# A change to a kernel

A Trainium2 kernel in raw Bass. Each change is traced through the code before it is run; then its result is given, and at the end why.

## The inputs

From the reference program:

~~~python
D_MODEL = 1024
BATCH = 1
SEQ = 256
DEPTH = 2
CHUNK = 64
N_MIXERS = 2
HEAD_SIZE = 64
N_HEADS = D_MODEL // HEAD_SIZE
D_FF = 4 * D_MODEL
CONV_WIDTH = 3
D_DECAY_LORA = 64
D_AAA_LORA = 64
D_MV_LORA = 32
D_GATE_LORA = 160
N_CONV_LAYERS = (DEPTH + 1) // 2
N_RWKV_LAYERS = DEPTH // 2
N_VRES = max(N_RWKV_LAYERS - 1, 0)
N_MOD = 6
NORM_EPS = 1e-6
GN_EPS = 64e-5
Q_BLOCK = 128
HEAD_DIM = 64
A_HEADS = D_MODEL // HEAD_DIM
A_KV_HEADS = 4
IDX_HEADS = 8
IDX_DIM = 64
TOPK_MAX = 256
B_HEADS = D_MODEL // HEAD_DIM
D_FF_2 = 4 * D_MODEL
ROPE_THETA = 10000.0
EPS = 1e-6
N_A = DEPTH // 2
N_B = DEPTH - N_A
A_Q = A_HEADS * HEAD_DIM
A_KV = A_KV_HEADS * HEAD_DIM
A_QI = IDX_HEADS * IDX_DIM
A_IN = A_Q + 2 * A_KV + A_QI + IDX_DIM + IDX_HEADS
A_SPLITS = [A_Q, A_Q + A_KV, A_Q + 2 * A_KV, A_Q + 2 * A_KV + A_QI, A_Q + 2 * A_KV + A_QI + IDX_DIM]
B_QK = B_HEADS * HEAD_DIM
B_KV_IN = 2 * B_QK + B_HEADS
_drawn_inputs = setup_inputs
def setup_inputs(seed=0):
    out = dict(first_inputs(seed))
    for name, value in second_inputs(seed + 1).items():
        if name != "x":
            out[name + "_2"] = value
    return out
def setup_inputs(seed=0):
    import zlib
    import numpy as np
    out = dict(_drawn_inputs(seed))
    spreads = {}
    factors = {'rw_w1': 6.603,
     'rw_w2': 5.769,
     'rw_a0': 2.797,
     'rw_a1': 3.127,
     'rw_a2': 2.884,
     'rw_ln_w': 2.964,
     'rw_ln_b': 4.306,
     'g_kv_2': 29.45,
     'g_attn_b_2': 28.976,
     'g_mlp_2': 4.816,
     'g_final_2': 30.468}
    for name, (base, spread) in spreads.items():
        noise = np.random.default_rng([zlib.crc32(name.encode()), seed]).standard_normal(out[name].shape)
        drawn = base * np.exp(spread * noise) if base else spread * noise
        out[name] = __import__('jax').numpy.asarray(drawn.astype(out[name].dtype))
    for name, factor in factors.items():
        out[name] = (out[name] * factor).astype(out[name].dtype)
    return out
~~~

## The kernel

This version passes the check below. Parts that the changes do not touch are left out, as marked.

~~~python
import itertools
from contextlib import ExitStack
import concourse.bass as bass
import numpy as np
from concourse import mybir
ALU = mybir.AluOpType
ACT = mybir.ActivationFunctionType
F32 = mybir.dt.float32
F32R = mybir.dt.float32r
AX_X = mybir.AxisListType.X
P = 128
SEQ = 256
# ... lines 13 to 17 left out
HD = 64
HEADS = D // HD
PAIRS = HEADS // 2
SLOTS = PAIRS // 2
CHUNK = 64
CHUNKS = SEQ // CHUNK
UC = 256
# ... lines 25 to 29 left out
DECAY = float(np.exp(-0.5))
# ... lines 31 to 34 left out
VEC_ADA_B, VEC_NORM_G, VEC_CONV_W, VEC_MU = 0, 96, 128, 152
VEC_W0, VEC_A0, VEC_KK, VEC_KA, VEC_RK, VEC_LNW, VEC_LNB = 200, 208, 216, 224, 232, 240, 248
VEC_C, VEC_FINAL, VEC_GA, VEC_GKV, VEC_GB, VEC_GMLP, VEC_GFIN = 256, 264, 272, 280, 288, 296, 312
N_VEC = 320
# ... lines 39 to 45 stand in the diff
for _part in CONST_PARTS:
    _at = CONST_AT[-1]
    for _name, _n in _part:
        CONST_COLS[_name] = (_at, _at + _n)
# ... lines 50 to 52 left out
def constant_table():
    t = np.zeros((P, N_CONST), np.float32)
    def put(name, a):
        lo, hi = CONST_COLS[name]
        t[:, lo:hi] = np.asarray(a, np.float32).reshape(P, hi - lo)
    i = np.arange(P)
    same_head = (i[:, None] // HD) == (i[None, :] // HD)
    put("ident", np.eye(P))
    put("mean", np.full((P, P), 1.0 / D))
    put("ones", np.ones((P, P)))
    put("head_ones", same_head)
    put("head_mean", same_head / HD)
    rot = np.zeros((P, P))
    for m in range(P):
        d = m % HD
# ... lines 68 to 75 stand in the diff
    pos = np.arange(SEQ)
    put("resets", np.broadcast_to(pos % CHUNK != 0, (P, SEQ)))
    inv = np.float32(1.0) / (np.float32(10000.0) ** (np.arange(0, HD, 2, dtype=np.float32) / np.float32(HD)))
    ang = inv.astype(np.float32)[:, None] * pos.astype(np.float32)[None, :]
    put("cos", np.tile(np.cos(ang), (4, 1)))
    put("sin", np.tile(np.sin(ang), (4, 1)))
    tok = np.arange(QT)[None, :, None] * P + i[:, None, None]
    packed = lambda a: np.concatenate([a[:, 0, 0:P], a[:, 1, :]], 1)
    put("admit", packed(np.where(pos[None, None, :] < (tok // CHUNK + 1) * CHUNK, 0.0, NEG)))
    put("causal", packed(np.where(pos[None, None, :] <= tok, 0.0, NEG)))
    return t
def build(nc, A, out):
    with ExitStack() as ctx:
        sems = {}
        def sem(name):
            if name not in sems:
                sems[name] = ctx.enter_context(nc.semaphore(name))
            return sems[name]
# ... lines 94 to 101 left out
        def new(name, shape, dt=F32):
            return at(name, shape, here(4 * int(np.prod(shape[1:]))), dt)
# ... lines 104 to 116 left out
        z_hi, z_lo = (at(n, FM, o, F32R) for n, o in zip(("z_hi", "z_lo"), act_off[2:]))
# ... lines 118 to 126 left out
        const = [at(f"const{i}", [P, n], o) for i, (n, o) in enumerate(zip(part_cols, const_off))]
# ... lines 128 to 135 left out
        rstd = new("rstd", [P, 3, SEQ])
        c_rep = new("c_rep", [P, KT, 32])
        def c_(name):
            lo, hi = CONST_COLS[name]
# ... lines 140 to 146 stand in the diff
        KEYS = (P, SEQ)
        QUERY = (slice(0, P), slice(P, PACK))
        HALF = D // 2
# ... lines 150 to 189 left out
        PACKED = [P, 2, CHUNKS, CHUNK]
        DOUBLE = [P, 2, CHUNKS, 2 * CHUNK]
        next_at = [0, 0]
        def pair_new(name, shape, dt=F32):
            off = act_off[0] + next_at[0]
            next_at[0] += 4 * int(np.prod(shape[1:]))
            assert next_at[0] <= 4 * FMB
            return at(name, shape, off)
        def scratch_new(name, shape):
            off = scr_off + next_at[1]
            next_at[1] += 4 * int(np.prod(shape[1:]))
            assert next_at[1] <= 26 * 1024
            return at(name, shape, off)
        v_tok, inv_t, bk_tok = [], [], []
        for i in range(2):
            v_tok.append(pair_new(f"v_tok{i}", PACKED))
            inv_t.append(pair_new(f"inv_t{i}", PACKED))
            bk_tok.append(pair_new(f"bk_tok{i}", [P, 2, 2, CHUNKS, CHUNK]))
        nb_t, nk_t = ([pair_new(f"{n}{i}", DOUBLE) for i in range(2)] for n in ("nb_t", "nk_t"))
        ar = [scratch_new("ar0", DOUBLE)]
        b_fm, k_fm = (scratch_new(n, PACKED) for n in ("b_fm", "k_fm"))
# ... lines 211 to 217 stand in the diff
        t1 = at("t1", PACKED, rstd_off)
        y_wkv, g_wkv = tmp, sq
        q_fm = at("q_fm", FM, r_off[0])
# ... lines 221 to 249 left out
        acc_first = ctx.enter_context(nc.psum_tensor("acc_first", [P, 2, 2, SEQ], F32))
        acc = [acc_first[:, i, :, :] for i in range(2)] + [ctx.enter_context(nc.psum_tensor(f"acc{i}", [P, 2, SEQ], F32)) for i in (2, 3)]
        gram_first = acc_first[:, :, :, :].rearrange("p m a s -> p m (a s)").rearrange("p m (c q) -> p m c q", c=CHUNKS)
        un_pair = ctx.enter_context(nc.psum_tensor("un", [P, 2, 2, SEQ], F32))
        side_pair = ctx.enter_context(nc.psum_tensor("side", [P, 2, 2, SEQ], F32))
        un = [un_pair[:, i, :, :] for i in range(2)]
        stat_ps, misc = side_pair[:, 0, :, :], side_pair[:, 1, :, :]
# ... lines 257 to 260 left out
        GROUP_PE = {**{s: {("t1", 3, 1): ("bonus", s - 2), ("dx", 3, 1): ("var", s - 2)} for s in (2, 3)},
                    4: {0: ("bonus", 2), 2: ("var", 2), 7: ("bonus", 3)}}
        GROUP_ACT = {**{s: {("t1", 2, 0): (("square", s - 2),), ("t1", 4, 0): (("shift", s - 2),),
                            ("t1", 4, 1): (("ln", s - 2), ("exp", s - 2), ("square_root", s - 2))} for s in (2, 3)},
# ... lines 265 to 278 left out
        def cols(w, c0, n=UC, r0=0):
# ... lines 280 to 345 left out
        inv_of = [inv_t[2], inv_t[0], inv_t[1], at("inv_t3", PACKED, r_off[4] + 6 * 1024)]
# ... lines 347 to 397 left out
        def raw_tile(t):
            return (acc[0], acc[1], stat_ps, misc)[t][:, 0, :] if t < 4 else acc[2 + t % 2][:, (t - 4) // 2, :]
        def turned_tile(t):
            return acc[t % 4][:, t // 4, :]
        ADA_SETS = 12
        ADA_PIECES = 4
# ... lines 404 to 423 left out
        WEIGHED_AT = dict(zip((0, 1, 2, 3, 4, 5, 6, 7, 18, 19, 20, 21, 22, 23, 24, 26, 27, 28, 29, 30, 31, 32, 33, 34, 35, 36, 37, 38), [k for k in ADA_LOADS if is_weighed(k)]))
# ... lines 425 to 438 left out
        def ada_sums(s):
            return un[0] if s in (1, LAST_SET) else misc
        def ada_turns(s):
            return un[0][:, 0, :] if s == LAST_SET else stat_ps[:, s % 2, :]
        WKV_LEVELS = range(1, 6)
        wkv_prepare = [("vt", 0, 0), ("t1", 1, 0), ("t1", 1, 1), ("gk", 0, 0), ("dx", 1, 0), ("tok", 0, 0), ("dx", 1, 1),
                       ("t1", 2, 0), ("tok", 0, 1), ("t1", 2, 1), ("dx", 2, 0), ("nk", 0, 0), ("dx", 2, 1)]
        for j in (3, 4):
            wkv_prepare += [("t1", j, 0), ("t1", j, 1), ("dx", j, 0), ("dx", j, 1)]
# ... lines 448 to 454 stand in the diff
            return m.rearrange("p (b two s) -> p b two s", two=2, s=1 << j)
        def early(m, j):
            return joined(m, j)[:, :, 0, :]
        def late(m, j):
            return joined(m, j)[:, :, 1, :]
        def wkv_steps(slot):
            if slot == 0:
                yield from ((step, 0, j, q) for step, j, q in (NEXT_GRAM, NEXT_START, NEXT_NB))
            if slot == SLOTS:
                yield from ((step, slot - 1, j, q) for step, j, q in wkv_chain)
                return
            for n, (step, j, q) in enumerate(wkv_prepare + LAST_STEPS[min(slot, 1)]):
                of_next = step in ("gb", "start", "nb")
                if slot + of_next < SLOTS:
                    yield step, slot + of_next, j, q
                if slot:
                    yield from ((step, slot - 1, c, 0) for (step, c, _), after in zip(wkv_chain, WKV_CHAIN_AFTER) if after == n)
        def step_key(slot, n, step, j, q):
            return n if slot == SLOTS else (step, j, q)
        HEAD = (slice(0, HD), slice(HD, P))
        def pair_banks(b, p):
            if b == 0 and p == 1:
                return acc[2], acc[3]
            return (acc[0], acc[1]) if p < (PAIRS_BESIDE if b else A_BESIDE) else (un[0], un[1])
        four_banks = (acc[3], acc[2], acc[3], un[0])
        def two_pairs(b, at_=0):
            return flat(b)[:, at_:at_ + P].rearrange("p (q s) -> p q s", q=2)
        def half_bank(b, at_):
            return flat(b)[:, 2 * P * at_:2 * P * (at_ + 1)].rearrange("p (c q) -> p c q", c=CHUNKS)
# ... lines 484 to 490 left out
        def _(sp):
            def load_unit(u):
                if u >= NSTAGE:
                    sp.wait_ge(lo_made, 2 * (u - NSTAGE + 1))
                if u == BESIDE_SLOT[0] + NSTAGE:
                    sp.wait_ge(sem("y_done"), CHUNKS)
                if u == BESIDE_SLOT[1] + NSTAGE:
                    sp.wait_ge(sem("y_done"), CHUNKS * 3)
# ... lines 499 to 519 left out
            for u in range(NU):
                if u == U_MLP[0] + 8:
                    sp.dma_start(const[1][:], A["const_table"][:, CONST_AT[1]:CONST_AT[2]]).then_inc(sem("const_mid_in"), 16)
                    sp.wait_ge(sem("x_ready"), x_done(N_MLP0))
                    for (lo, hi, _), name in zip(LORA_COLS, ("rw_w1", "rw_a1", "rw_g1")):
# ... lines 525 to 540 left out
                if u == U_F:
                    sp.wait_ge(sem("x_ready"), x_done(N_MLP2))
                    sp.dma_start(b_f[:], A["b_f_2"].unsqueeze(0).to_broadcast([P // HEADS, HEADS])).then_inc(bf_loaded, 16)
# ... lines 544 to 563 left out
            sem(n) for n in ("lora1_scaled", "lora1_done", "lora1_out", "lora1_turned", "lora2_done", "lora2_out"))
        xx_ready, mix_ready, mix_hi, mix_lo = (sem(n) for n in ("xx_ready", "mix_ready", "mix_hi", "mix_lo"))
        ka_mixed, kk0_ready, kksq_ready, ss_done, ss_ready, ss_root = (sem(n) for n in ("ka_mixed", "kk0_ready", "kksq_ready", "ss_done", "ss_ready", "ss_root"))
        cum_ready, exp_ready, built = (sem(n) for n in ("cum_ready", "exp_ready", "built"))
# ... lines 568 to 574 stand in the diff
        rk_ready, ycsq_ready, gn_var_done, gv_root, bonus_done, bonus_ready, bonus_shifted, bonus_gated, weighed, scaled, group_done, last_done = (
            sem(n) for n in ("rk_ready", "ycsq_ready", "gn_var_done", "gv_root", "bonus_done", "bonus_ready", "bonus_shifted",
                             "bonus_gated", "weighed", "scaled", "group_done", "last_done"))
        rot_done, rope_done, ki_copied, cos_done, kdup_ready = (sem(n) for n in ("rot_done", "rope_done", "ki_copied", "cos_done", "kdup_ready"))
# ... lines 579 to 586 left out
        def _(pool):
            G = nc.gpsimd
            chain = sem("pool_chain")
            count = [0]
            def link(ins):
                count[0] += 1
                ins.then_inc(chain, 1)
                pool.wait_ge(chain, count[0])
            pool.wait_ge(sem("lora1_loaded"), 16 * 3)
            pool.wait_ge(ada_summed, len(WEIGHED_SETS))
            for lo, hi, which in LORA_COLS:
                mu = vecT[:, VEC_MU + 8 * which:VEC_MU + 8 * which + 8].unsqueeze(2).to_broadcast([P, KT, hi - lo])
                G.tensor_tensor(lora1_mu[:, :, lo:hi], lora1[:, :, lo:hi], mu, ALU.mult).then_inc(lora1_scaled, 1)
            for m in range(KT):
                pool.wait_ge(mix_hi, m + 1)
                G.tensor_tensor(h_lo[:, m, :], mixf[:, m % 4, :], h_hi[:, m, :].bitcast(F32), ALU.subtract).then_inc(mix_lo, 1)
# ... lines 603 to 606 left out
            def build_bk(s):
                pool.wait_ge(sem("rw_ready"), s + 1)
                pool.wait_ge(sem("exp_ready"), 2 * s + 2)
                pool.wait_ge(tok_done, s)
                pool.wait_ge(gk_done, s)
                t = slice(2 * s, 2 * s + 2)
                G.tensor_tensor(b_fm[:].rearrange("p q c s -> p (q c s)"), rw_a[:, t, :].rearrange("p q s -> p (q s)"),
                                w_inv[:].rearrange("p q s -> p (q s)"), ALU.mult)
                G.tensor_tensor(k_fm[:].rearrange("p q c s -> p (q c s)"), rw_k[:, t, :].rearrange("p q s -> p (q s)"),
                                w_inv[:].rearrange("p q s -> p (q s)"), ALU.mult)
            def build_ar(s):
                if s == 2:
                    pool.wait_ge(lo_made, 2 * (BESIDE_SLOT[1] + 1))
                if s == 3:
                    pool.wait_ge(y_done, CHUNKS)
                t = slice(2 * s, 2 * s + 2)
                m, nkk, wc = packed(ar[SLOT_AR[s]][:]), in_chunks(rw_kk[:, t, :]), in_chunks(w_cum[:])
                G.tensor_copy(m[:, :, 0:1], nkk[:, :, 0:1])
                G.tensor_tensor(m[:, :, 1:CHUNK], nkk[:, :, 1:CHUNK], wc[:, :, 0:CHUNK - 1], ALU.mult)
                link(G.tensor_tensor(m[:, :, CHUNK:2 * CHUNK], in_chunks(rw_r[:, t, :]), wc, ALU.mult))
                G.engine_nop().then_inc(built, 1)
# ... lines 628 to 637 stand in the diff
                pool.wait_ge(y_out, CHUNKS * (j + 1))
                t = slice(*GN_GROUPS[j])
                G.tensor_tensor(rw_k[:, t, :], y_wkv[:, t, :], rw_k[:, t, :], ALU.mult).then_inc(weighed, 1)
            def group_gate(j):
                pool.wait_ge(bonus_shifted, j + 1)
                t = slice(*GN_GROUPS[j])
                G.tensor_tensor(rw_v[:, t, :], rw_v[:, t, :], g_wkv[:, t, :], ALU.mult).then_inc(bonus_gated, 1)
            def group_add(j):
                pool.wait_ge(scaled, j + 1)
                pool.wait_ge(bonus_gated, j + 1)
                t = slice(*GN_GROUPS[j])
# ... lines 649 to 674 stand in the diff
            group_add(2)
            group_weigh(3)
            pool.wait_ge(const_b_in, 16)
            pool.wait_ge(tables_made, 1)
            for r in range(N_ROPE):
# ... lines 680 to 683 left out
                G.tensor_tensor(rope_c[:, 0:n, :], rope_in[r % 2][:, 0:n, :], cos_root.unsqueeze(1).to_broadcast([P, n, SEQ]), ALU.mult)\
                    .then_inc(sem("cos_done"), 1)
                if r in (ROPE_K, ROPE_Q, ROPE_Q + 1):
# ... lines 687 to 689 left out
                    for s in range(2):
                        pool.wait_ge(hi_made, 2 * u + s + 1)
                        for kt in range(KT // 2 * s, KT // 2 * (s + 1)):
                            ins = G.tensor_tensor(w_lo[u % 2][:, kt, :], stage[u % NSTAGE][:, kt, :], w_hi[u % 2][:, kt, :].bitcast(F32), ALU.subtract)
                        ins.then_inc(lo_made, 1)
            pool.wait_ge(sem("cumk_ready"), 8)
            for p in range(PAIRS):
                if p >= 2:
                    pool.wait_ge(logits_read, PAIRS + p - 1)
                for qt in range(QT):
                    ins = G.tensor_tensor(pair_bias[p % 2][:, :, QUERY[qt]], causal[:, QUERY[qt]].unsqueeze(1).to_broadcast([P, 2, KEYS[qt]]),
# ... lines 701 to 703 left out
        def _(act):
            A_ = nc.scalar.activation
            def split_half(u, s):
# ... lines 707 to 714 left out
                if u == U_F:
                    A_(four_of(w_hi[u % 2], half), four_times(stage[u % NSTAGE], half), ACT.Copy).then_inc(hi_made, 1)
                    return
                A_(w_hi[u % 2][:, half, 0:n], stage[u % NSTAGE][:, half, 0:n], ACT.Copy).then_inc(hi_made, 1)
# ... lines 719 to 723 left out
            def link(ins):
                count[0] += 1
                ins.then_inc(chain, 1)
                act.wait_ge(chain, count[0])
# ... lines 728 to 746 left out
            def scale_high(n, a):
                if n in TURNED:
                    act.wait_ge(rms_ready, QT * n + a + 1)
                    A_(x_piece(xs_of(n), a, 1), x_piece(x, a, 1), ACT.Copy, scale=rms[:, a:a + 1]).then_inc(xs_high_made, 1)
# ... lines 751 to 788 left out
            def tiles_high(n, tiles, dst, gain_):
                for t in tiles:
# ... lines 791 to 795 left out
                    A_(dst[:, t, :], raw_tile(t), ACT.Copy, scale=gain_[:, t:t + 1]).then_inc(h_hi_made, 1)
# ... lines 797 to 824 left out
            def norm_split(n, gain_, shift, later=None, between=None):
                base = H_BASE[n]
                for t in range(KT):
# ... lines 828 to 835 left out
                    A_(h_hi[:, t, :], tmp[:, t, :], ACT.Copy).then_inc(h_hi_made, 1)
                if later is not None:
                    split(later)
            def row_copy(r, low, high):
                act.wait_ge(row_done, r + 1)
                A_(gate_rows[r][:, 0:HALF], flat(low), ACT.Copy)
                A_(gate_rows[r][:, HALF:D], flat(high), ACT.Copy).then_inc(row_out, 1)
            def z_split(zc, j):
                act.wait_ge(zf_ready, zf_count(zc))
                A_(z_hi[:, 2 * j:2 * j + 2, :], zf[zc % 2][:], ACT.Copy).then_inc(z_hi_made, 1)
            def evac(u, v, dst, scale=1.0):
                act.wait_ge(unit_done, u + 1)
                A_(dst, un[v % 2][:], ACT.Copy, scale=scale).then_inc(un_free, 1)
            def mlp(m, n_next, gain_next=None):
                u, v, zc = U_MLP[m], V_MLP[m], Z_MLP[m]
                for g in range(GROUPS):
                    for j in range(UPD):
# ... lines 853 to 856 left out
                        else:
                            act.wait_ge(unit_done, uu + 1)
                            A_(up_sum[j % 2][:], up_pair[j % 2][:, :, 1, :], ACT.Copy).then_inc(low_copied, 1)
# ... lines 860 to 886 left out
            def copy_set(i):
# ... lines 888 to 896 left out
                A_(ada_row[i % 2][:], ada_sums(i)[:, i % 2, :], ACT.Copy).then_inc(ada_copied, 1)
# ... lines 898 to 919 left out
            def mix_split(m):
                act.wait_ge(mix_ready, m + 1)
                A_(mix_dst[m // KT][:, m % KT, :], mixf[:, m % 4, :], ACT.Copy).then_inc(mix_hi, 1)
# ... lines 923 to 929 left out
            def wkv_build(s):
                if s:
                    act.wait_ge(built, s)
# ... lines 933 to 935 left out
            def lora1_outs():
                act.wait_ge(lora1_done, 1)
                A_(lora_tok[:, :, 0:RD], side_row[:, :, 0:RD], ACT.Tanh).then_inc(lora1_out, 1)
                A_(lora_tok[:, :, RD:P], side_row[:, :, RD:P], ACT.Copy).then_inc(lora1_out, 1)
                A_(lora_tok[:, :, P:2 * P], side_row[:, :, P:2 * P], ACT.Sigmoid).then_inc(lora1_out, 1)
                A_(lora_tok[:, :, 2 * P:3 * P].rearrange("p a (g c) -> p a g c", g=4),
                   side_row[:, :, 2 * P:P + RG].unsqueeze(2).to_broadcast([P, QT, 4, RG - P]), ACT.Sigmoid).then_inc(lora1_out, 1)
            def lora1_turned_out():
                act.wait_ge(lora1_turned, 1)
                A_(lora_h[:, 0:2, :], stat_ps[:, :, :], ACT.Copy).then_inc(lora1_out, 1)
                A_(lora_h[:, 2, :], misc[:, 0, :], ACT.Copy).then_inc(lora1_out, 1)
            def lora2_outs(half):
                for n in range(4):
# ... lines 949 to 951 left out
                    A_(rw_a[:, t, :], acc[n // 2][:, n % 2, :], ACT.Sigmoid, bias=vecT[:, VEC_A0 + t:VEC_A0 + t + 1]).then_inc(lora2_out, 1)
                    A_(rw_c[:, t, :], acc[2 + n // 2][:, n % 2, :], ACT.Sigmoid, bias=vecT[:, VEC_W0 + t:VEC_W0 + t + 1]).then_inc(lora2_out, 1)
# ... lines 954 to 991 left out
            for k in range(4):
                act.wait_ge(lora2_done, 4 + k + 1)
                A_(g_wkv[:, 2 * k:2 * k + 2, :], acc[k][:], ACT.Copy).then_inc(lora2_out, 1)
# ... lines 995 to 998 left out
            A_(end_of[:, 0, :, :], chunk_ends[:, 0, :, :], ACT.Exp, scale=-DECAY).then_inc(chain_input, 1)
            for rows, to in zip(HEAD, HEAD[::-1]):
                A_(end_of[to, 1, :, :], chunk_ends[rows, 1, :, :], ACT.Exp, scale=-DECAY).then_inc(chain_input, 1)
            def cross_operands(s, half):
                if half == 0:
                    act.wait_ge(built, s + 1)
                    if s == 0:
                        act.wait_ge(lo_made, 2 * (BESIDE_SLOT[1] + 1))
                    if s >= 2:
                        act.wait_ge(y_done, CHUNKS * (s - 1))
                A_(ar_crossed[s][HEAD[1 - half]], ar[SLOT_AR[s]][HEAD[half], 1, :, :], ACT.Copy).then_inc(chain_input, 1)
            def value_evac(j, bank):
                act.wait_ge(unit_done, U_RWV + j + 1)
                act.wait_ge(sem("rw_ready"), 2)
                A_(rw_v[:, 2 * j:2 * j + 2, :], bank[:], ACT.Copy).then_inc(un_free, 1)
            def beside_steps(slot, n):
                if slot == 0:
# ... lines 1016 to 1020 left out
                    if n == ("t1", 5, 1):
                        value_evac(3, misc)
                if (slot, n) in SPLIT_HIGH:
                    split_half(U_RWO + (slot > 0), SPLIT_HIGH[slot, n])
                if slot < SLOTS and n in CROSSED_AT[min(slot, 1)]:
                    cross_operands(slot, CROSSED_AT[min(slot, 1)].index(n))
            def rw_split(j):
# ... lines 1028 to 1031 left out
                act.wait_ge(y_done, CHUNKS * (SLOTS - 1 if j < 2 else SLOTS))
                A_(z_hi[:, 2 * j:2 * j + 2, :], rw_k[:, 2 * j:2 * j + 2, :], ACT.Copy).then_inc(z_hi_made, 1)
            def group_step(step, j):
                t = slice(*GN_GROUPS[j])
                if step == "high":
                    rw_split(j)
                elif step == "square":
                    act.wait_ge(y_out, CHUNKS * (j + 1))
                    A_(rw_kk[:, t, :], y_wkv[:, t, :], ACT.Square).then_inc(ycsq_ready, 1)
                elif step == "ln":
                    act.wait_ge(gn_var_done, j + 1)
                    link(A_(rw_kk[:, t, :], gn_bank[:, :, :], ACT.Ln, bias=eps_group))
                elif step == "exp":
                    link(A_(rw_kk[:, t, :], rw_kk[:, t, :], ACT.Exp, scale=-0.5))
                elif step == "square_root":
                    A_(rw_r[:, t, :], rw_kk[:, t, :], ACT.Square).then_inc(gv_root, 1)
                else:
                    act.wait_ge(bonus_ready, j + 1)
# ... lines 1050 to 1055 stand in the diff
                    if step == "vt":
                        act.wait_ge(v_done, s + 1)
                        act.wait_ge(lo_made, 2 * (BESIDE_SLOT[0] + 1))
                        for m in range(2):
                            A_(v_tok[SLOT_SET[s]][:, m, :, :], half_bank(un[m], 1), ACT.Copy).then_inc(tok_out, 1)
                    elif step == "tok":
# ... lines 1062 to 1069 stand in the diff
                    elif step == "rhs":
                        act.wait_ge(rhs_done, CHUNKS * s + j + 1)
                        A_(wkv_rhs[:], two_pairs(stat_ps), ACT.Copy).then_inc(rhs_out, 1)
                    elif step == "u":
                        if 0 < j < CHUNKS - 1:
                            act.wait_ge(state_ready, (CHUNKS - 1) * s + j)
                            for m in range(2):
                                ins = A_(state_kept[:, m, :], state[(j - 1) % 2][:, m, :], ACT.Copy, scale=w_end[:, 2 * s + m, j:j + 1])
# ... lines 1078 to 1083 stand in the diff
            group_step("square", 3)
            split_half(U_RWO + 2, 0)
            split_half(U_RWO + 2, 1)
            group_step("ln", 3)
# ... lines 1088 to 1092 left out
            row_copy(2, stat_ps, misc)
            last_splits(U_RWO, N_MLP1)
            norm_split(N_MLP1, gain[:, 3, :], mods[1][:, 24:32], U_MLP[1] + 1)
            row_copy(3, stat_ps, misc)
# ... lines 1097 to 1106 left out
            def pair_scale(b, p):
                act.wait_ge(sum_ready, b + p + 1)
                for o in range(2):
                    m = pair_probs[p % 2][:, o, QUERY[0]]
                    ins = A_(m, m, ACT.Copy, scale=pair_stat[p % 2][:, 2, 0, o:o + 1])
                ins.then_inc(p0_ready, 1)
            def pair_turned_out(b, p):
# ... lines 1114 to 1116 left out
                for o in range(2):
                    ins = A_(pair_turned[:, o, :, :], flat((stat_ps, misc)[o])[:, 0:3 * P].rearrange("p (c q) -> p c q", c=3), ACT.Copy)
                ins.then_inc(pt_out, 1)
            def four_high(b, j):
                act.wait_ge(pv_done, b + 2 * j + 2)
                A_(z_hi[:, 2 * j:2 * j + 2, :], four_banks[j][:], ACT.Copy).then_inc(z_hi_made, 1)
            def rope_load(u, v, r, n, scale=1.0):
# ... lines 1124 to 1126 left out
                A_(rope_in[r % 2][:, 0:n, :], un[v % 2][:, 0:n, :], ACT.Copy, scale=scale).then_inc(un_free, 1)
            rope_load(U_KI, V_A, ROPE_KI, 1)
            split(U_KI + 2)
            for j in range(2):
                rope_load(U_QI + j, V_A + 1 + j, ROPE_QI + j, 2)
                if j == 1:
                    act.wait_ge(rope_done, ROPE_KI + 1)
                    A_(ki_fm[HD:P, 0, :], ki_fm[0:HD, 0, :], ACT.Copy).then_inc(ki_copied, 1)
                split(U_QI + j + 2)
            rope_load(U_KA, V_A + 3, ROPE_K, 2)
            def score_relus(qt):
                act.wait_ge(score_done, qt + 1)
                for n in range(IDX_HEADS // 2):
# ... lines 1140 to 1142 left out
                    A_(score_r[n % 2][:, :, 0:KEYS[qt]], acc[n][:, :, 0:KEYS[qt]], ACT.Relu).then_inc(score_relu, 1)
# ... lines 1144 to 1158 left out
            for o, src in enumerate(HEAD):
                for to in HEAD:
                    A_(by_tile[to, :, o, :], kA_fm[src, :, :], ACT.Copy).then_inc(kdup_ready, 1)
# ... lines 1162 to 1194 left out
            A_(root_row, flat(acc[0])[:, 0:SEQ], ACT.Copy).then_inc(root_row_out, 1)
# ... lines 1196 to 1208 left out
            for m in range(1, B_BESIDE - 1):
                split(U_F + m + 2)
                if m in (3, 4):
                    for r in range(4):
                        act.wait_ge(f_bcast, m - 2)
                        A_(cum_k[:, 8 * (m - 3) + 2 * r:8 * (m - 3) + 2 * r + 2, :], acc[r][:], ACT.Copy).then_inc(cumk_ready, 1)
# ... lines 1215 to 1241 left out
        def _(dve):
# ... lines 1243 to 1245 left out
            def link(ins):
                count[0] += 1
                ins.then_inc(chain, 1)
                dve.wait_ge(chain, count[0])
# ... lines 1250 to 1477 left out
            V.tensor_copy(c_rep[:], c_silu.unsqueeze(2).to_broadcast([P, KT, 32])).then_inc(rep_ready, 1)
# ... lines 1479 to 1489 left out
            def weigh(slot):
# ... lines 1491 to 1494 left out
                to = ada_sum[n // ADA_PIECES % 2]
                dve.wait_ge(ada_landed[ada_slot(k) - ADA_ONCE], 16 * ada_landing(k))
                for t in range(2):
                    rows, by = ada_buf[ada_slot(k)][:, t, :], c_silu[:, 2 * q + t:2 * q + t + 1]
                    if q == 0 and t == 0:
                        if n >= 2 * ADA_PIECES:
                            dve.wait_ge(ada_summed, n // ADA_PIECES - 1)
                        V.tensor_scalar(to[:], rows, by, None, ALU.mult).then_inc(ada_weighed, 1)
                    else:
                        dve.wait_ge(ada_weighed, 2 * n + t)
                        V.scalar_tensor_tensor(out=to[:], in0=rows, scalar=by, in1=to[:], op0=ALU.mult, op1=ALU.add).then_inc(ada_weighed, 1)
# ... lines 1506 to 1596 left out
            for j in range(8):
# ... lines 1598 to 1612 left out
                        ins = V.tensor_tensor_scan(rw_c[:, t, :], c_("resets"), rw_c[:, t, :], 0.0, ALU.mult, ALU.add)
                    ins.then_inc(cum_ready, 1)
                if j == 6:
                    for k in range(4):
                        dve.wait_ge(ss_done, k + 1)
                        V.tensor_scalar(tmp[:, 2 * k:2 * k + 2, :], acc[k][:], 1e-24, None, ALU.max).then_inc(ss_ready, 1)
# ... lines 1619 to 1627 left out
            V.tensor_tensor(first_ar[:, :, 1:CHUNK], nkk[:, :, 1:CHUNK], wc[:, :, 0:CHUNK - 1], ALU.mult)
            link(V.tensor_tensor(first_ar[:, :, CHUNK:2 * CHUNK], by_chunk(rw_r[:, 0:2, :]), wc, ALU.mult))
            V.engine_nop().then_inc(built, 1)
# ... lines 1631 to 1633 left out
            def beside_steps(slot, n):
                if slot == 0 and n == ("vt", 0, 0):
                    split(U_RWV + 3)
                    mixer_inputs(2)
                    dve.wait_ge(chain_input, 3)
# ... lines 1639 to 1644 left out
            bc4 = lambda m, n: m.unsqueeze(1).to_broadcast([P, n, m.shape[-1]])
            in_line = lambda m: m.rearrange("p c s -> p (c s)")
            in_pairs = lambda m: m.unsqueeze(1).unsqueeze(1).to_broadcast([P, 2, CHUNKS, m.shape[-1]])
            def rw_split(j):
                dve.wait_ge(z_hi_made, Z_RW + j + 1)
                t = slice(2 * j, 2 * j + 2)
                V.tensor_tensor(z_lo[:, t, :], rw_k[:, t, :], z_hi[:, t, :].bitcast(F32), ALU.subtract).then_inc(z_lo_made, 1)
            def group_step(step, j):
                t = slice(*GN_GROUPS[j])
# ... lines 1654 to 1656 left out
                elif step == "bonus":
                    dve.wait_ge(bonus_done, j + 1)
                    V.tensor_tensor(rw_v[:, t, :], bonus_bank[:, :, :], rw_v[:, t, :], ALU.mult).then_inc(bonus_ready, 1)
                elif step == "add_eps":
                    dve.wait_ge(gv_root, j + 1)
                    V.scalar_tensor_tensor(out=s, in0=gn_bank[:, :, :], scalar=GN_EPS, in1=rw_r[:, t, :], op0=ALU.add, op1=ALU.mult).then_inc(eps_added, 1)
                elif step == "root":
                    dve.wait_ge(eps_added, j + 1)
                    link(V.scalar_tensor_tensor(out=s, in0=s, scalar=-3.0, in1=r, op0=ALU.add, op1=ALU.mult))
# ... lines 1666 to 1696 stand in the diff
                        ins = V.tensor_tensor(x_, late(flat(acc[2 + q])[:, 2 * P:4 * P], j), x_, ALU.add)
                        if j < WKV_LEVELS[-1]:
                            link(ins)
                            ins = V.transpose(in_line(xn), in_line(xt))
                        ins.then_inc(inv_ready, 1)
                    elif step == "sy":
                        c = j
                        if c < CHUNKS - 1:
# ... lines 1705 to 1708 left out
                            for m in range(2):
                                last, new_s = w_end[:, 2 * s + m, c:c + 1], two_pairs(misc)[:, m, :]
                                if c == 0:
                                    ins = V.tensor_scalar(state[0][:, m, :], new_s, last, None, ALU.mult)
                                else:
# ... lines 1714 to 1723 stand in the diff
            split_half(U_RWO + 2, 0)
            split_half(U_RWO + 2, 1)
            group_step("add_eps", 3)
# ... lines 1727 to 1738 left out
            def rope(r, n, dst, bank=misc):
                dve.wait_ge(rot_done, r + 1)
                link(V.tensor_tensor(dst, bank[:, 0:n, :], bc4(sin_root, n), ALU.mult))
# ... lines 1742 to 1804 left out
            V.tensor_tensor(cos_root, c_("cos"), flat(acc[0])[:, 0:SEQ], ALU.mult).then_inc(tables_made, 1)
# ... lines 1806 to 1907 left out
        def _(pe):
# ... lines 1909 to 2172 left out
            for j in range(10):
# ... lines 2174 to 2190 left out
                if j == 8:
# ... lines 2192 to 2195 left out
                    for t in (0, 2, 4, 6, 1, 3, 5, 7):
                        rows = slice(32 * (t // 2), 32 * (t // 2) + 32)
# ... lines 2198 to 2231 left out
            def output_rows(count):
                for u, a, i in itertools.islice(rwo_rows, count):
                    wide_unit(U_RWO + u, 2 * u, rwo_ready, blocks=range(a, a + 1), rows=range(i, i + 1))
            def by_head(out_, lhs, rhs, start=True, stop=True, cross=False):
                for rows, to in zip(HEAD, HEAD[::-1] if cross else HEAD):
                    ins = MM(out_[to], lhs[rows], rhs[rows], start=start, stop=stop, skip_group_check=True)
                return ins
            def last_of_y(i, c):
                for m in range(2):
                    ins = by_head(two_pairs(misc, P)[:, m, :], wkv_u[:, m, :], nb_t[i][:, m, c, CHUNK:2 * CHUNK], start=False)
                ins.then_inc(y_done, 1)
            for slot in range(SLOTS + 1):
                for n, (step, s, j, q) in enumerate(wkv_steps(slot)):
                    i, k_, r_ = s % 2, SLOT_SET[s], SLOT_AR[s]
                    n = step_key(slot, n, step, j, q)
                    xt, xn = inv_of[s][:, q, :, :], inv_x[:, q, :, :]
                    if step == "gb":
                        pe.wait_ge(built, s + 1)
                        pe.wait_ge(const_mid_in, 16)
                        if s:
                            pe.wait_ge(masked, 2 * s)
                        for c in range(CHUNKS):
                            for m in range(2):
                                ins = by_head(gram_first[:, m, c, :], b_fm[:, m, c, :], ar[r_][:, m, c, :], cross=m == 1)
                        ins.then_inc(g_done, 1)
                    elif step == "vt":
                        pe.wait_ge(tok_out, 4 * s)
                        if s == SLOTS - 1:
# ... lines 2260 to 2262 left out
                        for c in range(CHUNKS):
                            for m in range(2):
                                ins = by_head(half_bank(un[m], 1)[:, c, :], v[:, m, c, :], eye_centered, cross=m == 1)
                        ins.then_inc(v_done, 1)
                    elif step == "gk":
                        pe.wait_ge(masked, 2 * s + 1)
                        for c in range(CHUNKS):
                            for m in range(2):
                                ins = by_head(gram_first[:, m, c, :], k_fm[:, m, c, :], ar[r_][:, m, c, :], cross=m == 1)
                        ins.then_inc(gk_done, 1)
                    elif step == "tok":
                        if q == 0:
                            pe.wait_ge(tok_out, 4 * s + 2)
                        for c in range(CHUNKS):
                            for m in range(2):
                                ins = by_head(half_bank(un[m], q)[:, c, :], (b_fm, k_fm)[q][:, m, c, :], eye, cross=m == 1)
                        if q:
                            ins.then_inc(tok_done, 1)
# ... lines 2281 to 2293 stand in the diff
                        for c in range(CHUNKS):
                            ins = by_head(late(half_bank(acc[2 + q], 1)[:, c, :], j), t1[:, q, c, :], late(xt[:, c, :], j))
                        ins.then_inc(dx_done, 1)
                    elif step in ("rhs", "u", "sy"):
# ... lines 2298 to 2300 left out
                        rhs_, u_, s_, y_ = two_pairs(stat_ps), two_pairs(stat_ps, P), two_pairs(misc), two_pairs(misc, P)
                        if step == "rhs":
                            if c == 0:
                                pe.wait_ge(inv_ready, 10 * s + 10)
                                pe.wait_ge(tok_out, 4 * s + 4)
                                pe.wait_ge(masked, 2 * s + 2)
                                pe.wait_ge(un_free, freed(V_RKV + 11))
                            for m in range(2):
                                ins = by_head(rhs_[:, m, :], nk_t[i][:, m, c, 0:CHUNK], v_tok[k_][:, m, c, :], start=(m == 0), stop=(c == 0))
                            if c:
                                pe.wait_ge(state_ready, (CHUNKS - 1) * s + c)
                                if c == 1:
                                    pe.wait_ge(chain_input, 3 + 2 * s + 2)
                                for m in range(2):
                                    ins = by_head(rhs_[:, m, :], ar_of[m][:, 0:CHUNK], before[:, m, :], start=False)
# ... lines 2316 to 2318 left out
                        elif step == "u":
                            pe.wait_ge(rhs_out, k + 1)
                            for m in range(2):
                                ins = by_head(u_[:, m, :], inv_of[s][:, m, c, :], wkv_rhs[:, m, :])
                            ins.then_inc(u_done, 1)
                        else:
                            if k:
                                pe.wait_ge(y_out, k)
                            if c < CHUNKS - 1:
                                for m in range(2):
                                    by_head(s_[:, m, :], bk_tok[k_][:, m, 1, c, :], v_tok[k_][:, m, c, :], start=(m == 0), stop=False)
                            for m in range(2):
                                by_head(y_[:, m, :], v_tok[k_][:, m, c, :], nk_t[i][:, m, c, CHUNK:2 * CHUNK],
                                        start=(m == 0 and c == CHUNKS - 1), stop=False)
                                if c:
                                    by_head(y_[:, m, :], before[:, m, :], ar_of[m][:, CHUNK:2 * CHUNK], start=False, stop=False)
                            pe.wait_ge(u_out, k + 1)
                            if c < CHUNKS - 1:
                                for m in range(2):
                                    ins = by_head(s_[:, m, :], bk_tok[k_][:, m, 0, c, :], wkv_u[:, m, :], start=False)
# ... lines 2339 to 2360 left out
            def rot(r, n, v):
# ... lines 2362 to 2364 left out
                MM(misc[:, 0:n, :], rot_w, rope_in[r % 2][:, 0:n, :], start=True, stop=True).then_inc(rot_done, 1)
# ... lines 2366 to 2504 left out
            def forget_rows(n):
                for m in range(2):
                    for g in range(4):
                        rows, head = slice(32 * g, 32 * g + HEADS), 32 * g + 8 * n + 2 * g + m
# ... lines 2509 to 2588 left out
~~~

## The check

Each version is built for the chip and then run in the instruction-level simulator with its race detector on. The run must end, and the outputs must be finite and agree with the reference within bounds. A version can fail by a data race, a semaphore race, a deadlock, NaN or inf, wrong values, a read of memory that it has not written, or a refusal by the build. The simulator fills memory that was never written with NaN and refuses most reads of bytes that still belong to an earlier tile.

## Change 1, to the kernel above

~~~diff
--- before.py
+++ after.py
@@ -39,7 +39,7 @@
 VECTORS = ("ada_b", "norm_g", "conv_w", "rw_mu", "rw_w0", "rw_a0", "rw_k_k", "rw_k_a", "rw_r_k", "rw_ln_w", "rw_ln_b",
            "c", "final_g", "g_attn_a_2", "g_kv_2", "g_attn_b_2", "g_mlp_2", "g_final_2")
 CONST_PARTS = ((("ident", P), ("mean", P), ("ones", P), ("rot", P)),
-               (("head_ones", P), ("head_mean", P), ("level_t", 6 * CHUNK), ("masks", 2 * CHUNK), ("eye", CHUNK), ("resets", SEQ),
+               (("head_ones", P), ("head_mean", P), ("level_first", CHUNK), ("level_of", 5 * CHUNK), ("masks", 2 * CHUNK), ("eye", CHUNK), ("resets", SEQ),
                 ("eye_centered", CHUNK)),
                (("cos", SEQ), ("sin", SEQ), ("admit", P + SEQ), ("causal", P + SEQ)))
 CONST_COLS, CONST_AT = {}, [0]
@@ -68,8 +68,9 @@
         rot[m + HD // 2 if d < HD // 2 else m - HD // 2, m] = -1.0 if d < HD // 2 else 1.0
     put("rot", rot)
     s, q = i[:, None] % CHUNK, np.arange(CHUNK)[None, :]
-    levels = [(s >> (j + 1) == q >> (j + 1)) & ((q >> j) & 1 == 1) & ((s >> j) & 1 == 0) for j in range(6)]
-    put("level_t", np.stack(levels, 1))
+    paired = lambda early, late, j: (early >> (j + 1) == late >> (j + 1)) & ((late >> j) & 1 == 1) & ((early >> j) & 1 == 0)
+    put("level_first", paired(s, q, 0))
+    put("level_of", np.stack([paired(q, s, j) for j in range(1, 6)], 1))
     put("masks", np.concatenate([s < q, s <= q], 1))
     put("eye", s == q)
     put("eye_centered", (s == q) - np.float32(1.0 / HD))
@@ -140,7 +141,7 @@
             i = max(i for i in range(3) if CONST_AT[i] <= lo)
             return const[i][:, lo - CONST_AT[i]:hi - CONST_AT[i]]
         ident, mean_w, ones_w, head_ones, head_mean, rot_w = (c_(n) for n in ("ident", "mean", "ones", "head_ones", "head_mean", "rot"))
-        level_t = c_("level_t").rearrange("p (j q) -> p j q", j=6)
+        level_first, level_of = c_("level_first"), c_("level_of").rearrange("p (j q) -> p j q", j=5)
         eye, eye_centered = c_("eye"), c_("eye_centered")
         admit, causal = c_("admit"), c_("causal")
         PACK = P + SEQ
@@ -211,7 +212,6 @@
         w_cum, w_inv = (scratch_new(n, [P, 2, SEQ]) for n in ("w_cum", "w_inv"))
         inv_x = scratch_new("inv_x", PACKED)
         ar.append(scratch_new("ar1", DOUBLE))
-        n_m = [scratch_new(f"n_m{i}", PACKED) for i in range(2)]
         state = [scratch_new(f"state{i}", [P, 2, HD]) for i in range(2)]
         state_kept, wkv_rhs, wkv_u = (scratch_new(n, [P, 2, HD]) for n in ("state_kept", "wkv_rhs", "wkv_u"))
         w_end = scratch_new("w_end", [P, PAIRS, CHUNKS])
@@ -448,7 +448,7 @@
         LAST_LEVEL = [("t1", 5, 0), ("t1", 5, 1), ("dx", 5, 0), ("dx", 5, 1)]
         NEXT_GRAM, NEXT_START, NEXT_NB = ("gb", 0, 0), ("start", 0, 0), ("nb", 0, 0)
         LAST_STEPS = ([*LAST_LEVEL, NEXT_GRAM, NEXT_START, NEXT_NB],
-                      [NEXT_GRAM, *LAST_LEVEL[0:2], NEXT_START, *LAST_LEVEL[2:4], NEXT_NB])
+                      [NEXT_GRAM, *LAST_LEVEL[0:2], NEXT_START, NEXT_NB, *LAST_LEVEL[2:4]])
         WKV_CHAIN_AFTER = (0, 2, 3, 6, 8, 10, 12, 14, 16, 18, 20, 23)
         wkv_chain = [(step, c, 0) for c in range(CHUNKS) for step in ("rhs", "u", "sy")]
         def joined(m, j):
@@ -568,7 +568,7 @@
         g_done, v_done, gk_done, tok_done, tok_out, inv_ready, masked, chain_input = (
             sem(n) for n in ("g_done", "v_done", "gk_done", "tok_done", "tok_out", "inv_ready", "masked", "chain_input"))
         start_ready = sem("start_ready")
-        nm_ready, t1_done, t1_out, dx_done = (sem(n) for n in ("nm_ready", "t1_done", "t1_out", "dx_done"))
+        t1_done, t1_out, dx_done = (sem(n) for n in ("t1_done", "t1_out", "dx_done"))
         rhs_done, rhs_out, u_done, u_out, y_done, y_out, s_done, state_ready = (
             sem(n) for n in ("rhs_done", "rhs_out", "u_done", "u_out", "y_done", "y_out", "s_done", "state_ready"))
         kept_ready, eps_added = (sem(n) for n in ("kept_ready", "eps_added"))
@@ -628,10 +628,13 @@
             def gate_products(s):
                 t = slice(2 * s, 2 * s + 2)
                 spread = lambda vec: vecT[:, vec + 2 * s:vec + 2 * s + 2].unsqueeze(2).to_broadcast([P, 2, SEQ])
+                pool.wait_ge(built, s + 1)
+                pool.wait_ge(chain_input, 3)
                 link(G.tensor_tensor(rw_c[:, t, :], rw_r[:, t, :], rw_k[:, t, :], ALU.mult))
                 G.tensor_tensor(rw_c[:, t, :], rw_c[:, t, :], spread(VEC_RK), ALU.mult).then_inc(rk_ready, 1)
                 if s == 0:
                     pool.wait_ge(lora2_out, 20)
+                    pool.wait_ge(built, 1)
                 G.tensor_tensor(rw_k[:, t, :], g_wkv[:, t, :], spread(VEC_LNW), ALU.mult).then_inc(sem("gate_weighed"), 1)
             def group_weigh(j):
                 pool.wait_ge(sem("gate_weighed"), j + 1)
@@ -649,26 +652,15 @@
                 G.tensor_tensor(rw_k[:, t, :], rw_k[:, t, :], rw_v[:, t, :], ALU.add).then_inc(group_done, 1)
             pool.wait_ge(const_mid_in, 16)
             for s in range(SLOTS):
-                for j in WKV_LEVELS[1:]:
-                    for q in range(2):
-                        if j == 2:
-                            pool.wait_ge(masked, 2 * s + 1)
-                        else:
-                            pool.wait_ge(t1_done, 10 * s + 2 * (j - 3) + q + 1)
-                        G.tensor_tensor(n_m[(j - 1) % 2][:, q, :, :], nb_t[s % 2][:, q, :, 0:CHUNK],
-                                        level_t[:, j, :].unsqueeze(1).to_broadcast([P, CHUNKS, CHUNK]), ALU.mult).then_inc(nm_ready, 1)
-                    if j == (2 if s else 4) and s + 1 < SLOTS:
-                        build_bk(s + 1)
-                    if j == (3 if s else 5) and s + 1 < SLOTS:
-                        build_ar(s + 1)
-                    if j == 4 and s >= 2:
-                        group_weigh(s - 2)
-                    if j == 4 and s >= 3:
-                        group_add(s - 3)
+                if s + 1 < SLOTS:
+                    build_bk(s + 1)
+                    build_ar(s + 1)
+                if s >= 2:
+                    group_weigh(s - 2)
                 gate_products(s)
                 if s >= 2:
                     group_gate(s - 2)
-            group_add(1)
+                    group_add(s - 2)
             group_weigh(2)
             group_gate(2)
             group_gate(3)
@@ -1050,6 +1042,13 @@
                     for t in (2 * j, 2 * j + 1):
                         ins = A_(rw_v[:, t, :], rw_v[:, t, :], ACT.Identity, bias=vecT[:, VEC_LNB + t:VEC_LNB + t + 1])
                     ins.then_inc(bonus_shifted, 1)
+            def keep_y(s, c):
+                act.wait_ge(y_done, CHUNKS * s + c + 1)
+                cols = slice(CHUNK * c, CHUNK * (c + 1))
+                A_(y_wkv[:, 2 * s, cols], two_pairs(misc, P)[:, 0, :], ACT.Copy)
+                for rows, to in zip(HEAD, HEAD[::-1]):
+                    ins = A_(y_wkv[to, 2 * s + 1, cols], two_pairs(misc, P)[rows, 1, :], ACT.Copy)
+                ins.then_inc(y_out, 1)
             for slot in range(SLOTS + 1):
                 for n, (step, s, j, q) in enumerate(wkv_steps(slot)):
                     n = step_key(slot, n, step, j, q)
@@ -1062,8 +1061,6 @@
                         if q == 1 and s + 1 < SLOTS:
                             wkv_build(s + 1)
                     elif step == "t1":
-                        act.wait_ge(t1_done, 10 * s + 2 * (j - 1) + q + 1)
-                        A_(t1[:, q, :, :], half_bank(acc[2 + q], 0), ACT.Copy).then_inc(t1_out, 1)
                         if j == 2:
                             act.wait_ge(tok_done, s + 1)
                             A_(bk_tok[SLOT_SET[s]][:, q, :, :, :].rearrange("p b c s -> p (b c s)"), flat(un[q]), ACT.Copy).then_inc(tok_out, 1)
@@ -1078,6 +1075,10 @@
                             ins.then_inc(kept_ready, 1)
                         act.wait_ge(u_done, CHUNKS * s + j + 1)
                         A_(wkv_u[:], two_pairs(stat_ps, P), ACT.Copy).then_inc(u_out, 1)
+                        if j:
+                            keep_y(s, j - 1)
+                    elif step == "sy" and j == CHUNKS - 1:
+                        keep_y(s, j)
                     beside_steps(slot, n)
                     for group in GROUP_ACT.get(slot, {}).get(n, ()):
                         group_step(*group)
@@ -1666,31 +1667,28 @@
                 else:
                     dve.wait_ge(weighed, j + 1)
                     V.scalar_tensor_tensor(out=rw_k[:, t, :], in0=rw_k[:, t, :], scalar=-0.5, in1=s, op0=ALU.mult, op1=ALU.mult).then_inc(scaled, 1)
-            def keep_y(s, c):
-                dve.wait_ge(y_done, CHUNKS * s + c + 1)
-                cols = slice(CHUNK * c, CHUNK * (c + 1))
-                V.tensor_copy(y_wkv[:, 2 * s, cols], two_pairs(misc, P)[:, 0, :])
-                for rows, to in zip(HEAD, HEAD[::-1]):
-                    ins = V.tensor_copy(y_wkv[to, 2 * s + 1, cols], two_pairs(misc, P)[rows, 1, :])
-                ins.then_inc(y_out, 1)
             for slot in range(SLOTS + 1):
                 for n, (step, s, j, q) in enumerate(wkv_steps(slot)):
                     n = step_key(slot, n, step, j, q)
                     xt, xn = inv_of[s][:, q, :, :], inv_x[:, q, :, :]
                     if step == "start":
                         dve.wait_ge(g_done, s + 1)
-                        link(V.tensor_tensor(inv_of[s][:], gram_first[:, :, :, 0:CHUNK], in_pairs(level_t[:, 0, :]), ALU.mult))
+                        link(V.tensor_tensor(inv_of[s][:], gram_first[:, :, :, 0:CHUNK], in_pairs(level_first), ALU.mult))
                         link(V.tensor_tensor(inv_of[s][:], inv_of[s][:], in_pairs(eye), ALU.add))
                         for m in range(2):
                             if s:
                                 dve.wait_ge(t1_done, 10 * s - 2 + m + 1)
-                            V.tensor_tensor(n_m[0][:, m, :, :], gram_first[:, m, :, 0:CHUNK], bc4(level_t[:, 1, :], CHUNKS), ALU.mult)
                             V.transpose(in_line(inv_x[:, m, :, :]), in_line(inv_of[s][:, m, :, :])).then_inc(start_ready, 1)
                     elif step == "nb":
+                        if s >= 2:
+                            dve.wait_ge(y_done, CHUNKS * (s - 1))
                         V.tensor_tensor(nb_t[s % 2][:], gram_first, in_pairs(c_("masks")), ALU.mult).then_inc(masked, 1)
                     elif step == "nk":
                         dve.wait_ge(gk_done, s + 1)
                         V.tensor_tensor(nk_t[s % 2][:], gram_first, in_pairs(c_("masks")), ALU.mult).then_inc(masked, 1)
+                    elif step == "t1":
+                        dve.wait_ge(t1_done, 10 * s + 2 * (j - 1) + q + 1)
+                        V.tensor_tensor(t1[:, q, :, :], half_bank(acc[2 + q], 0), bc4(level_of[:, j - 1, :], CHUNKS), ALU.mult).then_inc(t1_out, 1)
                     elif step == "dx":
                         dve.wait_ge(dx_done, 10 * s + 2 * (j - 1) + q + 1)
                         x_ = late(in_line(xt), j)
@@ -1714,10 +1712,6 @@
                                     ins = V.scalar_tensor_tensor(out=state[c % 2][:, m, :], in0=new_s, scalar=last, in1=state_kept[:, m, :],
                                                                  op0=ALU.mult, op1=ALU.add)
                             ins.then_inc(state_ready, 1)
-                        else:
-                            keep_y(s, c)
-                    elif step == "u" and j:
-                        keep_y(s, j - 1)
                     beside_steps(slot, n)
                     for group in GROUP_DVE.get(slot, {}).get(n, ()):
                         group_step(*group)
@@ -2281,13 +2275,13 @@
                     elif step == "t1":
                         if j == 1:
                             pe.wait_ge(start_ready, 2 * s + q + 1)
+                            pe.wait_ge(masked, 2 * s + 1)
                             if s:
                                 pe.wait_ge(inv_ready, 10 * s - 2 + q + 1)
                         else:
                             pe.wait_ge(inv_ready, 10 * s + 2 * (j - 2) + q + 1)
-                            pe.wait_ge(nm_ready, 8 * s + 2 * (j - 2) + q + 1)
                         for c in range(CHUNKS):
-                            ins = by_head(half_bank(acc[2 + q], 0)[:, c, :], n_m[(j - 1) % 2][:, q, c, :], xn[:, c, :])
+                            ins = by_head(half_bank(acc[2 + q], 0)[:, c, :], nb_t[i][:, q, c, 0:CHUNK], xn[:, c, :])
                         ins.then_inc(t1_done, 1)
                     elif step == "dx":
                         pe.wait_ge(t1_out, 10 * s + 2 * (j - 1) + q + 1)
~~~

### Trace

1. Diff in order.
- CONST_PARTS: `level_t` (6*64) becomes `level_first` (64) plus `level_of` (5*64), still 384 columns.
- constant_table: `paired(early, late, j)`. `level_first` is `paired(s, q, 0)`; `level_of` is `paired(q, s, j)` for j=1..5.
- `n_m` scratch is removed (2 × 2048 bytes), so `state`, `state_kept`, `wkv_rhs`, `wkv_u`, `w_end` move down 4096 bytes.
- LAST_STEPS[1]: `nb` moves before `dx 5`.
- `nm_ready` is gone.
- Pool: new waits on `built` and `chain_input`; the n_m loop goes; builds, weigh and add are reordered.
- ACT: loses the t1 copy and gains `keep_y` (misc → y_wkv).
- DVE: loses `keep_y`, gains t1 with mask; `nb` gains a `y_done` wait.
- PE: t1 reads `nb_t` directly, with a `masked` wait in place of `nm_ready`.

2. Constants. `s` is (128,1) and `q` is (1,64), so each `paired` is (128,64). The stack on axis 1 is (128,5,64) and `put` reshapes it to 320 columns. The rearrange uses j=5, and DVE reads `level_of[:, j - 1, :]`: j=1 gives index 0, j=5 gives index 4. Shifts bind before `==`, so the expression means what it reads. Indices agree.

3. Is the algebra kept? Old: T1[r,c] = sum over s of N[s,r]·L_j[s,r]·X[s,c], X being block diagonal with blocks of 2^j. L_j is one only for s in the early half and r in the late half of one 2^(j+1) block. X then forces c into the block of s, the early half. New: the sum uses all of N, then multiplies by one where r (partition) is late and c (column) is early in the same block. For such c, X[s,c] is nonzero only for s in that early block, so the sum has the same terms.
- j=1: r=2, c=0 uses s=0,1 in both.
- j=5: r=40, c=3 uses s in 0..31 in both.
- Entries with r and c in one block, or from lower levels, are zeroed by the mask.
- `V.transpose` works in 32×32 blocks, and before level 5 X stays inside 32-blocks.

`nb_t` columns 0:64 hold N with s<q, and N from the same gram. Values match up to rounding.

4. Operands of the new t1: `half_bank(acc[2 + q], 0)` is [P,4,64] fp32 PSUM, `bc4(...)` is [P,4,64] SBUF, output `t1[:, q]` is [P,4,64] SBUF. There is one PSUM tensor input, which the Trainium skill's PSUM page allows VectorE. Legal.

5. Who orders `nb_t` before PE reads it? PE at j=1 waits `masked, 2 * s + 1`. Increments come in the order nb0=1, nk0=2, nb1=3, nk1=4. For s=0 that is 1, for s=3 it is 7, which is nb3. Later levels follow on the same queue. Does `nb` arrive without needing t1 of its own slot? Yes: it is issued in the previous slot's last steps, or at the start of slot 0's last-steps list for slot 1.

6. Is `nb_t[s%2]` still in use when rewritten? Slot steps number 21 + 7, so gb=21, t1=22 and 23, start=24, nb=25, dx=26 and 27. The previous slot's last `sy` comes after 23. `nb` for s=2 is issued in slot 1 and waits `y_done, CHUNKS * (s - 1)` = 4, the end of slot 0's chain; s=3 waits 8. Those chain reads use `nb_t[i]` in `last_of_y`, which increments `y_done`. Reads by t1 of slot s-2 are older on PE. `nk` of s follows that `nb` on DVE, and the chain readers of `nk_t` precede that `y_done`. Could the wait hang? The old DVE `keep_y` waited for the same count after step 23, and PE needs only `u_out`, `y_out` and DVE work already issued. No cycle shows.

7. t1 buffer and bank on DVE. For j=2, q=0: PE t1 waits `inv_ready`, then writes acc[2] half 0 after DVE finished dx 1. DVE waits `t1_done`, reads acc[2], increments `t1_out`; PE dx waits `t1_out` before writing half 1. DVE's dx then waits `dx_done`. PE and DVE alternate on each bank, and ACT no longer touches it here. Rewriting `t1[:, q]` follows DVE's wait for dx of the previous level, PE's last reader. At slot change, `inv_ready 10*s - 2 + q + 1` still guards j=1. `inv_x` is overwritten in `start` only after the retained `t1_done, 10 * s - 2 + m + 1`.

8. ACT now reads misc while DVE reads `s_` in the same bank. The Trainium skill's PSUM page says that two engines reading one bank and quadrant at once collide, so an order is needed. Which comes first? DVE's read at `sy` c ends in `state_ready`. ACT's `keep_y(c)` waits `y_done`, raised by `last_of_y(i, c)`. The `u` branch has no call to it, and PE must have made it before `sy` c+1, because `sy` c+1 waits `y_out, k`. That leaves the lines after rhs c+1 (2316-2318) or the end of `sy` c (2339-2360), which are left out. The rhs already waits `state_ready, (CHUNKS - 1) * s + c`. `last_of_y` itself writes misc, so an unordered placement would already collide with DVE's read in the version that passes. This is therefore closed by the state wait, with the call's place inferred. At c=3 there is no state read.

9. PE's next write of misc at `sy` c waits `y_out, k` (ACT's read finished), and DVE's read finished by `state_ready` at rhs c. At c=0 of a new slot, k=4s needs keep_y(s-1,3), issued on ACT at the last `sy`. Total `y_out` is 16. ACT issues `u_out` before `keep_y`, so PE is not starved. The ACT square waits for `y_out` as well, and Pool's weigh waits `y_out` before reading y_wkv. Partition-crossing ACT copies already occur in `end_of`.

10. What else did DVE's keep_y waits guard? State[0] is rewritten at c=2 while PE reads it for c=1. The s product at c=2 follows those y products in PE order, and DVE consumes that product; the exact wait is in left-out lines (1705-1708). ACT's kept copy has `kept_ready`. Covered as far as printed.

11. Pool, s=0: build_bk(1) waits `tok_done` 1 and `gk_done` 1, and build_ar(1) raises `built` to 2. Then `wait_ge(built, 1)`: could Pool's own increment meet it instead of DVE's? PE's gb(0) waits `built` 1 before gk and tok, so DVE's increment precedes Pool's. At s=3 the wait is for 4 = 1 + 3 builds, already made. `chain_input` 3 comes from ACT's first three increments; cross_operands come later on ACT. These waits cover `rw_c` and slot 0's `rw_k`, `rw_r`; for s≥1 build_bk(s) already waited `exp_ready`.

12. Pool reordering: is there a deadlock? s=2: build_bk(3) needs tok of slot 2, build_ar(3) needs `y_done` 4, group_weigh(0) needs `y_out` 4, then gate_products(2), group_gate(0), group_add(0) waiting `scaled` 1. Formerly group_add(0) stood before the n_m of slot 3 level 5, so `scaled` 1 was reachable before that. It needs `weighed` 1, already given. PE no longer waits for n_m, and bonus 3 needs gate_products(3), which follows at s=3. group_add(1) still follows group_gate(1) and precedes group_weigh(2). No cycle.

13. Early builds: b_fm, k_fm are guarded by `tok_done` and `gk_done`. ar for slot 3 is guarded by `y_done` 4. w_cum is refilled by ACT only after `built`. PE's lost `nm_ready` guarded only n_m.

14. Scratch: the pieces printed before n_m sum to 18432 bytes, so `w_end` moves from offset 25088 to 20992. What used those bytes in an earlier phase is left out; the neighbouring bytes were already wkv scratch. This cannot be closed on the page.

15. Weighing: no certain failure found. The riskiest new access is ACT's read of misc beside DVE's, closed by `pe.wait_ge(state_ready, ...)` ahead of `last_of_y`. Residual doubts are the shifted `w_end` and hidden group placement. The forecast is that the kernel passes.

Verdict before the run: it passes the check (chance of passing: 80 in 100).

### Result

The version passed the check. It also gave the right result on a Trainium2 chip.

## Why change 1 passed

A near version failed with a data race:

~~~text
RaceCondition: Single-core race (core 0)
WRITE(nb_t0_133) without proper synchronization with prior op READ(nb_t0_133) which is PE instruction #3354, but this WRITE is only synchronized with PE instructions through #3345.
Prior Instruction I-9624 :  PE Matmult wait:S[u_out]>=4 out=[dt.float32@side_set+640:[[1024, 64], [1, 64]]] in=[dt.float32@nb_t0_133_set+448:[[1024, 64], [1, 64]], dt.float32@wkv_u_148_set:[[128, 64], [1, 64]]] start_tensor_calc=False stop_tensor_calc=True tile_size=(64, 64) tile_position=(0, 0) 
[cut]
~~~

From that version to this one:

~~~diff
--- before.py
+++ after.py
@@ -1681,4 +1681,6 @@
                             V.transpose(in_line(inv_x[:, m, :, :]), in_line(inv_of[s][:, m, :, :])).then_inc(start_ready, 1)
                     elif step == "nb":
+                        if s >= 2:
+                            dve.wait_ge(y_done, CHUNKS * (s - 1))
                         V.tensor_tensor(nb_t[s % 2][:], gram_first, in_pairs(c_("masks")), ALU.mult).then_inc(masked, 1)
                     elif step == "nk":
~~~

The likeliest break is the rewrite of `nb_t[s % 2]`. Slot 2's `nb` writes the same tile as slot 0's, while PE may still be running slot 0's chain inside slot 1.

DVE's `keep_y(s, 3)` used to wait `y_done` for 4s+4 at the chain's last `sy`, which comes before the next `nb` on that queue. The change moves `keep_y` to ACT, so that order leaves DVE. The added `dve.wait_ge(y_done, CHUNKS * (s - 1))` restores it: 4 for s=2 and 8 for s=3. Each count is reached by the last `last_of_y` of the slot that used the tile.

The near version lacks exactly this wait. Its message names a write of `nb_t0_133` against PE #3354, with PE known only through #3345. That read is at `nb_t0_133_set+448`, which is 3·128+64: m=0, c=3, second half. Its output is `side_set+640`, the y half of `misc`, and it waits `u_out` for 4. It is therefore `last_of_y` of slot 0, chunk 3, and the write is likely slot 2's `nb`.

The rule comes from the message: a write must be synchronized with the earlier read on another engine. The level mask, now applied to the product, keeps the same terms because X is block diagonal.

The trace in hindsight. The forecast was right. Step 6 decided it: it names `nb_t[s%2]`, the counts 4 and 8, and the `last_of_y` reads that the near version's message shows.

Step 5 is false where it says slot 1's `nb` comes "at the start of slot 0's last-steps list". `[*LAST_LEVEL, NEXT_GRAM, NEXT_START, NEXT_NB]` puts it last, seventh of seven. The `masked` counts there hold.

Step 8 inferred the place of `last_of_y` from left-out lines and leaned on the passing version. Step 10 rested on left-out lines for the state guard, step 13 partly for `w_cum`, and step 14 left the shifted scratch bytes open. The result settles these doubts for this program, in the simulator; the chip run showed the right result.

To carry over. When a consumer such as `keep_y` moves to another engine, list every later write on the old engine that its semaphore wait also ordered, and check that the write of each reused buffer such as `nb_t` still follows, on that engine, a wait reaching the last reader, its own or an earlier one (as `nk_t` has through the wait at `nb`).
